# A change to a kernel

A Trainium2 kernel in Tile for eight cores. Each change is traced through the code before it is run; then its result is given, and at the end why.

## The inputs

From the reference program:

~~~python
D_MODEL = 1024
BATCH = 1
SEQ = 512
DEPTH = 2
N_META = 16
N_A = DEPTH // 2
N_B = DEPTH - N_A
N_HEADS = 8
HEAD_DIM = D_MODEL // N_HEADS
D_FF = 2816
CONV_WIDTH = 3
BLOCK = 128
PAD = (-N_META) % BLOCK
LN_EPS = 1e-5
DEEPNORM_ALPHA = (2 * DEPTH) ** 0.25
DEEPNORM_BETA = (8 * DEPTH) ** -0.25
NEG_INF = -1e30
kernel_name = "yoco_shortconv_fox_macaron_deepnorm"
_drawn_inputs = setup_float32
def setup_float32(seed: int = 0) -> dict:
    key = jax.random.key(0)
    ks = jax.random.split(key, 20)
    f32 = jnp.float32
    def nrm(k, shape, scale):
        return jax.random.normal(k, shape, f32) * scale
    d_s = D_MODEL ** -0.5
    f_s = D_FF ** -0.5
    x = nrm(ks[0], (BATCH, SEQ, D_MODEL), 1.0)
    meta = nrm(ks[1], (N_META, D_MODEL), 1.0)
    ffn1_wg = nrm(ks[2], (DEPTH, D_MODEL, D_FF), d_s)
    ffn1_wu = nrm(ks[3], (DEPTH, D_MODEL, D_FF), d_s)
    ffn1_wd = nrm(ks[4], (DEPTH, D_FF, D_MODEL), f_s * DEEPNORM_BETA)
    ffn2_wg = nrm(ks[5], (DEPTH, D_MODEL, D_FF), d_s)
    ffn2_wu = nrm(ks[6], (DEPTH, D_MODEL, D_FF), d_s)
    ffn2_wd = nrm(ks[7], (DEPTH, D_FF, D_MODEL), f_s * DEEPNORM_BETA)
    ln_gain = 1.0 + nrm(ks[8], (DEPTH, 3, D_MODEL), 0.02)
    ln_bias = nrm(ks[9], (DEPTH, 3, D_MODEL), 0.02)
    conv_w_in = nrm(ks[10], (N_A, D_MODEL, 3 * D_MODEL), d_s)
    conv_w = nrm(ks[11], (N_A, CONV_WIDTH, D_MODEL), CONV_WIDTH ** -0.5)
    conv_w_out = nrm(ks[12], (N_A, D_MODEL, D_MODEL), d_s * DEEPNORM_BETA)
    w_k = nrm(ks[13], (D_MODEL, D_MODEL), d_s)
    w_v = nrm(ks[14], (D_MODEL, D_MODEL), d_s * DEEPNORM_BETA)
    w_f = nrm(ks[15], (D_MODEL, N_HEADS), d_s * 0.5)
    kv_w = jnp.concatenate([w_k, w_v, w_f], axis=1)
    f_bias = 3.0 + nrm(ks[16], (N_HEADS,), 0.5)
    attn_w_q = nrm(ks[17], (N_B, D_MODEL, D_MODEL), d_s)
    attn_w_o = nrm(ks[18], (N_B, D_MODEL, D_MODEL), d_s * DEEPNORM_BETA)
    return {"x": x, "meta": meta,
            "ffn1_wg": ffn1_wg, "ffn1_wu": ffn1_wu, "ffn1_wd": ffn1_wd,
            "ffn2_wg": ffn2_wg, "ffn2_wu": ffn2_wu, "ffn2_wd": ffn2_wd,
            "ln_gain": ln_gain, "ln_bias": ln_bias,
            "conv_w_in": conv_w_in, "conv_w": conv_w, "conv_w_out": conv_w_out,
            "kv_w": kv_w, "f_bias": f_bias,
            "attn_w_q": attn_w_q, "attn_w_o": attn_w_o}
def setup_float32(seed=0):
    import zlib
    import numpy as np
    out = dict(_drawn_inputs(seed))
    spreads = {}
    factors = {'meta': 10.935, 'f_bias': 26.624, 'attn_w_q': 2.986}
    for name, (base, spread) in spreads.items():
        noise = np.random.default_rng([zlib.crc32(name.encode()), seed]).standard_normal(out[name].shape)
        drawn = base * np.exp(spread * noise) if base else spread * noise
        out[name] = __import__('jax').numpy.asarray(drawn.astype(out[name].dtype))
    for name, factor in factors.items():
        out[name] = (out[name] * factor).astype(out[name].dtype)
    return out
def setup_inputs():
    return {k: jnp.asarray(v).astype(jnp.bfloat16) for k, v in setup_float32(0).items()}
~~~

## The kernel

This version passes the check below.

~~~python
from concourse import mybir
import concourse.bass as bass
from concourse.masks import make_identity, make_causal_mask
CORES = ("core_a", "core_b", "hbm")
def input_shard_spec():
    return {
        "ffn1_wg": (None, None, CORES),
        "ffn1_wu": (None, None, CORES),
        "ffn1_wd": (None, CORES, None),
        "ffn2_wg": (None, None, CORES),
        "ffn2_wu": (None, None, CORES),
        "ffn2_wd": (None, CORES, None),
        "conv_w": (None, None, CORES),
        "conv_w_out": (None, CORES, None),
        "attn_w_q": (None, None, CORES),
        "attn_w_o": (None, CORES, None),
        "f_bias": (CORES,),
    }
GROUPS = [list(range(8))]
ALPHA = 4.0 ** 0.25
EPS = 1e-5
FT = ((0, 128), (128, 128), (256, 96))
SEED = -1.8343391965361263e-20
C3, CA, CB, CC = -0.31380043, 2.525840348338506, -1.675495131029699, 2.764005295886142
DG = ((0, 3), (3, 6), (6, 8))
NCH = 4
T0 = (0, 144, 272, 400)
NS = (144, 128, 128, 128)
NT0 = (18, 16, 16, 16)
KT = [(0, 16), (16, 144), (144, 272), (272, 400), (400, 528)]
BANKS = {"mm": 5, "ln": 2, "tr": 1}
LOAD_START = 15.0
LOAD_DUTY = 0.42
WARM = 0.0
NSEMS = 12
def PS(li, c):
    return (li, c) != (5, 3)
def RS(li, c):
    return False
def PR(li, c):
    return -(li * 4 + c)
class Plan:
    COLL = (0.65, 0.35)
    def __init__(self):
        self.ops = []
        self.last_w = {}
        self.readers = {}
        self.cur = 0
    def bank(self, kind):
        return {"kind": kind, "ops": [], "tile": None}
    def op(self, eng, dur, fn, r=(), w=(), b=(), prio=None, table=None, release=0.0, kind=None):
        i = len(self.ops)
        deps = set()
        for k in r:
            deps |= self.last_w.get(k, set())
            self.readers.setdefault(k, set()).add(i)
        for k in w:
            deps |= self.last_w.get(k, set()) | self.readers.get(k, set())
            self.last_w[k] = {i}
            self.readers[k] = set()
        deps.discard(i)
        for x in b:
            x["ops"].append(i)
        engs = (eng,) if isinstance(eng, str) else eng
        self.ops.append(dict(i=i, engs=engs, dur=dur, fn=fn, deps=deps, b=b, prio=self.cur if prio is None else prio, table=table, release=release, kind=kind, w=list(w)))
        return i
    @staticmethod
    def lat(a, e, b):
        if a["kind"] == "coll":
            return Plan.COLL[1]
        if a["kind"] == "rs":
            return 2.9
        if a["kind"] == "load":
            return 1.0
        if b["kind"] == "rs":
            return 0.25
        pre = Plan.COLL[0] if b["kind"] == "coll" else 0.15
        if e == "PE":
            return 0.0 if "PE" in b["engs"] else 0.2
        return pre
    def schedule(self):
        ops = self.ops
        n = len(ops)
        succ = [[] for _ in range(n)]
        for o in ops:
            for d in o["deps"]:
                succ[d].append(o["i"])
        tail = [0.0] * n
        for o in reversed(ops):
            i = o["i"]
            tail[i] = o["dur"] + max([Plan.lat(o, o["engs"][0], ops[s]) + tail[s] for s in succ[i]], default=0.0)
        pending = [len(o["deps"]) for o in ops]
        ready = [o["release"] for o in ops]
        free = {"PE": 0.0, "DVE": 0.0, "ACT": 0.0, "POOL": 0.0, "DMA": 0.0, "NET": 0.0}
        table = None
        slots = {k: [0.0] * c for k, c in BANKS.items()}
        left = {}
        cand = set(o["i"] for o in ops if not o["deps"])
        end = [0.0] * n
        start = [0.0] * n
        placed = [None] * n
        def alloc_at(o):
            t = 0.0
            for x in o["b"]:
                if "slot" not in x:
                    f = [s for s in slots[x["kind"]] if s is not None]
                    if not f:
                        return None
                    t = max(t, min(f))
            return t
        done = 0
        while done < n:
            opts = []
            for i in cand:
                o = ops[i]
                a = alloc_at(o)
                if a is None:
                    continue
                for e in o["engs"]:
                    t = max(ready[i], free[e], a)
                    opts.append((t, e, i))
            assert opts, "no operation can run"
            t0 = min(t for t, _, _ in opts)
            best = min((x for x in opts if x[0] <= t0 + 1e-9), key=lambda x: (-ops[x[2]]["prio"], -tail[x[2]], x[2]))
            t, e, i = best
            o = ops[i]
            cand.discard(i)
            dur = o["dur"]
            if e == "ACT" and o["table"] is not None and table not in o["table"]:
                table = o["table"][0]
                dur += 1.3
            for x in o["b"]:
                if "slot" not in x:
                    s = min((s for s in range(len(slots[x["kind"]])) if slots[x["kind"]][s] is not None), key=lambda s: slots[x["kind"]][s])
                    x["slot"] = s
                    slots[x["kind"]][s] = None
                    x["left"] = len(x["ops"])
                    x["end"] = 0.0
            start[i], end[i], placed[i] = t, t + dur, e
            free[e] = t + dur
            for x in o["b"]:
                x["left"] -= 1
                x["end"] = max(x["end"], t + dur + 0.2)
                if x["left"] == 0:
                    slots[x["kind"]][x["slot"]] = x["end"]
            for s in succ[i]:
                pending[s] -= 1
                ready[s] = max(ready[s], end[i] + Plan.lat(o, e, ops[s]))
                if pending[s] == 0:
                    cand.add(s)
            done += 1
        self.start, self.end, self.placed = start, end, placed
        return sorted(range(n), key=lambda i: (start[i], i))
def kernel(tc, ins, outs):
    nc = tc.nc
    bf = mybir.dt.bfloat16
    f32 = mybir.dt.float32
    i32 = mybir.dt.int32
    A = mybir.ActivationFunctionType
    Op = mybir.AluOpType
    X = mybir.AxisListType.X
    V = nc.vector
    S = nc.scalar
    G = nc.gpsimd
    out = outs[0]
    class PE:
        last = None
        def matmul(self, *a, **k):
            self.last = nc.tensor.matmul(*a, **k)
        def transpose(self, *a, **k):
            self.last = nc.tensor.transpose(*a, **k)
    T = PE()
    SYNC = mybir.DependencyInfo(mybir.DependencyClass.Sync, mybir.DependencyReason.DATA)
    RSQ = (
        (3, 2, SEED, 2, Op.mult, Op.mult, ("r",), "r2"),
        (4, 3, SEED, 1, Op.mult, Op.mult, ("r2", "v"), "w"),
        (6, 4, CB, 4, Op.add, Op.mult, ("w",), "q"),
        (7, 4, -CA, 2, Op.add, Op.mult, ("w", "r"), "f"),
        (5, 6, CC, 7, Op.add, Op.mult, ("q", "f"), "rs"),
    )
    P = Plan()
    op = P.op
    def mmt(n, cols):
        return n * max(0.027, cols * 0.000514)
    def vt_(cols, rate=0.96):
        return 0.065 + cols / rate / 1000
    with (
        tc.tile_pool(name="w", bufs=1) as wp,
        tc.tile_pool(name="act", bufs=1) as ap,
        tc.tile_pool(name="ps", bufs=1, space=bass.MemoryType.PSUM) as pp,
    ):
        made = {}
        def at(shape, dt, name):
            if name not in made:
                made[name] = ap.tile(shape, dt, name=name)
            return made[name]
        banks = {k: [pp.tile([128, 8, 128], bf, name=f"tr{i}") if k == "tr" else pp.tile([128, 512], f32, name=f"{k}{i}") for i in range(c)]
                 for k, c in BANKS.items()}
        def B(x):
            return banks[x["kind"]][x["slot"]]
        pid = nc.sync.partition_id()
        pidg = nc.gpsimd.partition_id()
        def evac(dst, src, eng):
            if eng == "ACT":
                S.copy(dst, src)
            else:
                V.tensor_copy(dst, src)
        EV = ("ACT", "DVE")
        load_clock = [0.0]
        def load(key, us, dst, src, late=True):
            rel = 1.2
            if late:
                rel = LOAD_START + load_clock[0] / LOAD_DUTY
                load_clock[0] += us
            i = op("DMA", us, lambda e: nc.sync.dma_start(out=dst(), in_=src()), w=[key], kind="load", release=rel)
            P.ops[i]["prio"] = -100 - i / 1000
            P.ops[i]["late"] = late
        xs = wp.tile([128, 4, 1024], bf, name="xs")
        xm = wp.tile([16, 1024], bf, name="xm")
        lnp_raw = wp.tile([48, 2, 128], bf, name="lnp_raw")
        cw_raw = wp.tile([128, 3], bf, name="cw_raw")
        fb_raw = wp.tile([128, 1], bf, name="fb_raw")
        W = {}
        def load_w(name, l, cols, late=True, key=None):
            t = wp.tile([128, 8, cols], bf, name=f"{name}_{l}")
            src = lambda: ins[name][l].rearrange("(k p) f -> p k f", p=128)
            n = 2 if cols > 128 else 1
            for a in range(n):
                ks = slice(a * 8 // n, (a + 1) * 8 // n)
                load((name, l, a), cols * 8 / 1310 / n, lambda ks=ks: t[:, ks], lambda ks=ks: src()[:, ks], late)
            return t, [(name, l, a) for a in range(n)]
        def load_wd(name, l, late=True):
            t = wp.tile([128, 3, 1024], bf, name=f"{name}_{l}")
            load((name, l, 0), 1.58, lambda: t[:, 0:2], lambda: ins[name][l, 0:256].rearrange("(k p) d -> p k d", p=128), late)
            load((name, l, 1), 0.6, lambda: t[0:96, 2], lambda: ins[name][l, 256:352], late)
            return t, [(name, l, 0), (name, l, 1)]
        def load_cols(name, src, offs, tot):
            t = wp.tile([128, 8, tot], bf, name=name)
            b = 0
            for i, (o, n) in enumerate(offs):
                load((name, i), 1.46 if n > 1 else 0.45, lambda b=b, n=n: t[:, :, b:b + n],
                     lambda o=o, n=n: src.rearrange("(k p) c -> p k c", p=128)[:, :, bass.ds(pid * n + o, n)])
                b += n
            return t, [(name, i) for i in range(len(offs))]
        def load_row(name):
            t = wp.tile([128, 1024], bf, name="r_" + name)
            load((name, 0), 0.8, lambda: t[:], lambda: ins[name][0])
            return t, [(name, 0)]
        def xload(c):
            load(("xs", c), 0.78, lambda: xs[:, c], lambda: ins["x"][0, c * 128:(c + 1) * 128], False)
        load(("xm",), 0.09, lambda: xm[:], lambda: ins["meta"][:, :], False)
        xload(0)
        W["g", 0, 1] = load_w("ffn1_wg", 0, 352, False)
        xload(1)
        W["u", 0, 1] = load_w("ffn1_wu", 0, 352, False)
        load(("lnp0",), 0.07, lambda: lnp_raw[:, 0], lambda: ins["ln_gain"][:, :, :].rearrange("l s (k p) -> (l s k) p", p=128), False)
        load(("lnp1",), 0.07, lambda: lnp_raw[:, 1], lambda: ins["ln_bias"][:, :, :].rearrange("l s (k p) -> (l s k) p", p=128), False)
        xload(2)
        W["d", 0, 1] = load_wd("ffn1_wd", 0, False)
        xload(3)
        load(("cw_raw",), 0.17, lambda: cw_raw[:], lambda: ins["conv_w"][0].rearrange("j c -> c j"), False)
        load(("fb_raw",), 0.06, lambda: fb_raw[:], lambda: ins["f_bias"][None, :].to_broadcast([128, 1]), False)
        wcin, wcin_k = load_cols("wcin", ins["conv_w_in"][0], ((1024, 128), (2048, 128), (0, 128)), 384)
        wcout, wcout_k = load_row("conv_w_out")
        for s in ("g", "u"):
            W[s, 0, 2] = load_w("ffn2_w" + s, 0, 352)
        W["d", 0, 2] = load_wd("ffn2_wd", 0)
        wkv, wkv_k = load_cols("wkv", ins["kv_w"], ((0, 128), (1024, 128), (2048, 1)), 257)
        for s in ("g", "u"):
            W[s, 1, 1] = load_w("ffn1_w" + s, 1, 352)
        W["d", 1, 1] = load_wd("ffn1_wd", 1)
        wq, wq_k = load_w("attn_w_q", 0, 128)
        wo, wo_k = load_row("attn_w_o")
        for s in ("g", "u"):
            W[s, 1, 2] = load_w("ffn2_w" + s, 1, 352)
        W["d", 1, 2] = load_wd("ffn2_wd", 1)
        ident = wp.tile([128, 128], bf, name="ident")
        make_identity(nc, ident[:])
        onesd = wp.tile([128, 128], bf, name="onesd")
        V.memset(onesd[:], 1.0 / 1024)
        gexp = wp.tile([128, 2, 48, 18], bf, name="gexp")
        cdiag = wp.tile([128, 3, 128], bf, name="cdiag")
        cmask = wp.tile([128, 128], bf, name="cmask")
        utri = wp.tile([128, 128], f32, name="utri")
        onesf = wp.tile([128, 128], f32, name="onesf")
        ones3 = wp.tile([3, 128], bf, name="ones3")
        fg = wp.tile([128, 6, 5], f32, name="fg")
        pre = wp.tile([128, 6], f32, name="pre")
        fc = wp.tile([128, 5, 3], bf, name="fc")
        fb = wp.tile([128, 1], f32, name="fb")
        ubuf = wp.tile([128, 2 + 528], bf, name="ubuf")
        lng = wp.tile([128, 2, 48], bf, name="lng")
        cw = wp.tile([128, 3], f32, name="cw")
        s5 = wp.tile([1, 1], bf, name="s5")
        kT = wp.tile([128, 528], bf, name="kT")
        vt = wp.tile([128, 5, 128], bf, name="vt")
        ct = wp.tile([3, 528], bf, name="ct")
        op("ACT", 0.06, lambda e: S.activation(s5[0:1, 0:1], ident[0:1, 0:1], A.Silu), w=["s5"], table=("silu",))
        wb = P.bank("mm")
        for _ in range(7):
            op("PE", 0.43, lambda e: [T.matmul(B(wb)[:, 0:128], lhsT=onesd[:], rhs=onesd[:], start=True, stop=True) for _ in range(4)], b=[wb], release=0.8)
        def setup():
            x = P.bank("tr")
            def tr(e):
                for j in range(2):
                    T.transpose(B(x)[:, j, 0:48], lnp_raw[:, j], ident[0:48, 0:48])
            op("PE", 0.15, tr, r=[("lnp0",), ("lnp1",)], w=["lngp"], b=[x])
            op("DVE", 0.2, lambda e: V.tensor_copy(lng[:], B(x)[:, 0:2, 0:48]), r=["lngp"], w=["lng"], b=[x])
            for li in range(6):
                for j in range(2):
                    op("POOL", 0.35, lambda e, j=j, li=li: G.tensor_copy(
                        gexp[:, j, li * 8:(li + 1) * 8], lng[:, j, li * 8:(li + 1) * 8].unsqueeze(2).to_broadcast([128, 8, 18])),
                        r=["lng"], w=[("gexp", j, li)])
                if li == 0:
                    op("POOL", 0.2, lambda e: G.tensor_copy(cw[:], cw_raw[:]), r=[("cw_raw",)], w=["cw"])
                    def cd(e):
                        G.memset(ubuf[:, 0:2], 0.0)
                        for j in range(3):
                            G.tensor_scalar(out=cdiag[:, j], in0=ident[:], scalar1=cw[:, j:j + 1], scalar2=None, op0=Op.mult)
                    op("POOL", 1.0, cd, r=["cw"], w=["cdiag"])
            def rest(e):
                make_causal_mask(nc, cmask[:], -1e30)
                G.memset(onesf[:], 1.0)
                G.memset(utri[:], 1.0)
                G.affine_select(out=utri[:], in_=utri[:], compare_op=Op.is_ge, fill=0.0, base=0, pattern=[[1, 128]], channel_multiplier=-1)
                G.memset(ones3[:], 1.0)
                G.memset(fg[:, 0], 1e30)
                G.memset(pre[:, 0:1], 0.0)
                G.tensor_copy(fb[:], fb_raw[:])
            op("POOL", 4.0, rest, r=[("fb_raw",)], w=["consts"])
        def transpose_in(c, dst, parts):
            for src, key, lo, n in parts:
                x = P.bank("tr")
                def tr(e, src=src, n=n, x=x):
                    for k in range(8):
                        T.transpose(B(x)[:, k, 0:n], src[:, k * 128:(k + 1) * 128], ident[0:n, 0:n])
                op("PE", 0.53 if n > 16 else 0.22, tr, r=[key], w=[("trx", c, lo)], b=[x])
                for a in (0, 4):
                    op(EV, vt_(4 * n), lambda e, a=a, lo=lo, n=n, x=x: evac(dst[:, a:a + 4, lo:lo + n], B(x)[:, a:a + 4, 0:n], e),
                       r=[("trx", c, lo)], w=[("h", c, a, lo)], b=[x])
        class Rows:
            def __init__(self, tile, flat, keys, lo=0):
                self.tile, self.flat, self.lo, self.keys = tile, flat, lo, keys
            def rhs(self, k):
                return self.tile[:, k, self.lo:] if self.flat else self.tile[:, :, k, :]
        def mm8(x, lo, n, lhs, h, rows=128):
            def f(e):
                for k in range(8):
                    T.matmul(B(x)[0:rows, lo:lo + n], lhsT=lhs(k), rhs=h.rhs(k), start=(k == 0), stop=(k == 7))
            return f
        def down(c, li, wfn, wk, rhs, rk, ks, N, nt):
            part = at([128, 64 * NT0[c]], bf, f"part{c}")[:, 0:64 * nt].rearrange("p (s k t) -> p s k t", s=8, k=8)
            for gi, (d0, d1) in enumerate(DG):
                x = P.bank("mm")
                def mm(e, d0=d0, d1=d1, x=x):
                    for d in range(d0, d1):
                        for i, (k, kn) in enumerate(ks):
                            T.matmul(B(x)[:, (d - d0) * N:(d - d0 + 1) * N], lhsT=wfn(k, kn, d), rhs=rhs[0:kn, k], start=(i == 0), stop=(i == len(ks) - 1))
                op("PE", mmt((d1 - d0) * len(ks), N), mm, r=wk + rk, w=[("dn", c, gi)], b=[x])
                op(EV, vt_((d1 - d0) * N), lambda e, d0=d0, d1=d1, x=x: evac(
                    part[:, :, d0:d1].rearrange("p s d t -> p d s t"),
                    B(x)[:, 0:(d1 - d0) * N].rearrange("p (d s t) -> p d s t", s=8, t=nt), e),
                    r=[("dn", c, gi)], w=[("part", c, gi)], b=[x])
            return part
        def ffn(c, li, l, s, h, N, nt):
            P.cur = PR(li, c)
            (wg, wgk), (wu, wuk), (wd, wdk) = W["g", l, s], W["u", l, s], W["d", l, s]
            act = at([128, 3, N], bf, f"act{c}_{N}")
            sg = at([128, 3, N], bf, f"sg{c}_{N}")
            th = at([128, 3, N], f32, f"th{c % 2}") if l == 1 else None
            for w, wk, nm in ((wg, wgk, "g"), (wu, wuk, "u")):
                x = P.bank("mm")
                for i, (f0, fn) in enumerate(FT):
                    op("PE", mmt(8, N), mm8(x, i * N, N, lambda k, w=w, f0=f0, fn=fn: w[:, k, f0:f0 + fn], h, fn),
                       r=wk + h.keys, w=[("p" + nm, c, i)], b=[x])
                for pi, (p, a, b) in enumerate(((128, 0, 2), (96, 2, 3))):
                    cols = (b - a) * N
                    pk = [("p" + nm, c, i) for i in range(a, b)]
                    src = lambda x=x, p=p, a=a, b=b: B(x)[0:p, a * N:b * N]
                    fl = lambda t, p=p, a=a, b=b: t[0:p, a:b].rearrange("p a n -> p (a n)")
                    if nm == "u":
                        op("DVE", vt_(cols), lambda e, src=src, fl=fl: V.scalar_tensor_tensor(
                            out=fl(act), in0=fl(sg), scalar=0.5 if l == 0 else 0.25, in1=src(), op0=Op.mult, op1=Op.mult),
                            r=pk + [("sg", c, pi)], w=[("act", c, pi)], b=[x])
                    elif l == 0:
                        op("ACT", 0.06 + cols / 1200, lambda e, src=src, fl=fl: S.activation(fl(sg), src(), A.Silu),
                           r=pk, w=[("sg", c, pi)], b=[x], table=("silu",))
                    else:
                        op("ACT", 0.06 + cols / 1200, lambda e, src=src, fl=fl: S.activation(fl(th), src(), A.Tanh, scale=0.5),
                           r=pk, w=[("th", c % 2, pi)], b=[x], table=("silu", "exp"))
                        op("DVE", vt_(cols), lambda e, src=src, fl=fl: V.scalar_tensor_tensor(
                            out=fl(sg), in0=fl(th), scalar=1.0, in1=src(), op0=Op.add, op1=Op.mult),
                            r=pk + [("th", c % 2, pi)], w=[("sg", c, pi)], b=[x])
            return down(c, li, lambda k, kn, d: wd[0:kn, k, d * 128:(d + 1) * 128], wdk, act, [("act", c, 0), ("act", c, 1)],
                        [(i, fn) for i, (_, fn) in enumerate(FT)], N, nt)
        def exchange(c, nt, dst, src, r, w, tile, part=None, **pat):
            sem = sems[2 * c + ("repeat" in pat)]
            rs = "reduce" in pat
            def go(e):
                inc = cc.remote_dma_broadcast_einops(dst(), src(), remote_sem=sem, **pat)
                cc.wait_inc(sem, inc, acquire=[tile[:]], acquire_for_writing=[part] if rs else [])
            if not rs:
                op("DMA", 0.82 if nt == 18 else 0.73, go, r=r, w=w, kind="coll")
                return
            told = sems[8 + c]
            word = FLAGS[c]
            def tell(e):
                inc = cc.remote_dma_broadcast_einops(word[:, :, :], part[:, 0, 0, 0:1], remote_sem=told, repeat="R p f -> S p R f")
                cc.wait_inc(told, inc, acquire=[word[:], part])
            op("DMA", 0.05, tell, r=r, w=[("word", c)], kind="coll")
            op("NET", 0.05, go, r=r + [("word", c)], w=w + r, kind="rs")
        def reduce_ln(c, li, part, nt, hres, hk, final=False):
            n = 8 * nt
            yy = at([128, 8, 2, nt], bf, f"yy{c}_{nt}")
            y = yy[:, :, 0]
            x = P.bank("ln")
            pk = [("part", c, g) for g in range(3)]
            if RS(li, c):
                recv = RSUM[c]
                exchange(c, nt, lambda: recv[:, 0:n], lambda: part.rearrange("p s k t -> p (s k t)"), pk, [("rsum", c)], recv, part,
                         reduce="R p (S f) -> S p f", op=Op.add)
                op("DVE", vt_(n), lambda e: V.scalar_tensor_tensor(
                    out=y, in0=hres, scalar=ALPHA, in1=recv[:, 0:n].rearrange("p (k t) -> p k t", k=8), op0=Op.mult, op1=Op.add),
                   r=[("rsum", c), hk], w=[("y", c)])
            else:
                recv = RECV[c]
                exchange(c, nt, lambda: recv[:, :, 0:n], lambda: part.rearrange("p s k t -> p s (k t)"), pk, [("recv", c)], recv,
                         rearrange="R p S f -> S p R f")
                m = 8
                if PS(li, c):
                    m = 4
                    op("DVE", vt_(4 * n, 1.92), lambda e: V.tensor_tensor(out=recv[:, 0:4, 0:n], in0=recv[:, 0:4, 0:n], in1=recv[:, 4:8, 0:n], op=Op.add),
                       r=[("recv", c)], w=[("recv", c)])
                def sm8(e):
                    for r in range(m):
                        T.matmul(B(x)[:, 0:n], lhsT=ident[:], rhs=recv[:, r, 0:n], start=(r == 0), stop=(r == m - 1))
                op("PE", mmt(m, n), sm8, r=[("recv", c)], w=[("sum", c)], b=[x])
                op("DVE", vt_(n), lambda e: V.scalar_tensor_tensor(
                    out=y, in0=hres, scalar=ALPHA, in1=B(x)[:, 0:n].rearrange("p (k t) -> p k t", k=8), op0=Op.mult, op1=Op.add),
                   r=[("sum", c), hk], w=[("y", c)], b=[x])
            def sq(e):
                if e == "ACT":
                    S.activation(yy[:, :, 1], y, A.Square)
                else:
                    V.tensor_tensor(out=yy[:, :, 1], in0=y, in1=y, op=Op.mult)
            op(("DVE", "ACT"), vt_(n, 1.9), sq, r=[("y", c)], w=[("y2", c)])
            st = lambda a, b: B(x)[:, 160 + a * nt:160 + b * nt]
            def stats(e):
                for k in range(8):
                    T.matmul(st(0, 2), lhsT=onesd[:], rhs=yy[:, k].rearrange("p a t -> p (a t)"), start=(k == 0), stop=(k == 7))
            op("PE", mmt(8, 2 * nt), stats, r=[("y", c), ("y2", c)], w=[("st", c)], b=[x])
            sm = at([128, 8, nt], f32, f"sm{c}_{nt}")
            bc = lambda a: a.unsqueeze(1).to_broadcast([128, 8, nt])
            z = at([128, 2, 8, nt], bf, f"z{c}_{nt}")
            gk = lambda j: gexp[:, j, li * 8:(li + 1) * 8, 0:nt]
            K = lambda *a: [("lnk", c) + (i,) for i in a]
            op("ACT", 0.07, lambda e: S.activation(sm[:, 0], st(0, 1), A.Square), r=[("st", c)], w=K("m2"), b=[x])
            op("DVE", 0.09, lambda e: V.scalar_tensor_tensor(out=sm[:, 1], in0=st(1, 2), scalar=EPS, in1=sm[:, 0], op0=Op.add, op1=Op.subtract),
               r=[("st", c)] + K("m2"), w=K("v"), b=[x])
            op("DVE", vt_(n), lambda e: V.tensor_tensor(out=z[:, 0], in0=y, in1=bc(st(0, 1)), op=Op.subtract), r=[("st", c), ("y", c)], w=K("z0"), b=[x])
            op("DVE", 0.085, lambda e: V.tensor_scalar(out=sm[:, 2].bitcast(i32), in0=sm[:, 1].bitcast(i32), scalar1=1, scalar2=-1,
                                                      op0=Op.logical_shift_right, op1=Op.bitwise_xor), r=K("v"), w=K("r"))
            op("DVE", vt_(n, 1.9), lambda e: V.tensor_tensor(out=z[:, 1], in0=z[:, 0], in1=gk(0), op=Op.mult), r=K("z0") + [("gexp", 0, li)], w=K("z1"))
            for o_, a, sc, b, p0, p1, rr, ww in RSQ:
                op("DVE", 0.09, lambda e, o_=o_, a=a, sc=sc, b=b, p0=p0, p1=p1: V.scalar_tensor_tensor(
                    out=sm[:, o_], in0=sm[:, a], scalar=sc, in1=sm[:, b], op0=p0, op1=p1), r=K(*rr), w=K(ww))
            zr = at([128, 8, nt], bf, f"zr{c}_{nt}")
            op("DVE", vt_(n), lambda e: V.scalar_tensor_tensor(out=zr[:], in0=bc(sm[:, 5]), scalar=SEED * C3, in1=z[:, 1], op0=Op.mult, op1=Op.mult),
               r=K("rs", "z1"), w=K("zr"))
            if not final:
                hs = at([128, 8, nt], bf, f"hs{c}_{li % 2}_{nt}")
                op("DVE", vt_(n, 1.9), lambda e: V.tensor_tensor(out=hs[:], in0=zr[:], in1=gk(1), op=Op.add),
                   r=K("zr") + [("gexp", 1, li)], w=[("hs", c, li % 2)])
                return hs
            o = at([128, nt, 4, 2], bf, f"of{c}")
            op("DVE", vt_(n), lambda e: V.tensor_tensor(out=o[:].rearrange("p t k j -> p (k j) t"), in0=zr[:], in1=gk(1), op=Op.add),
               r=K("zr") + [("gexp", 1, li)], w=[("o", c)])
            return o
        def gather(c, li, hs, nt, flat=False):
            if flat:
                hT = HFLAT[c]
                dst, pat = hT[:].rearrange("p k (r t) -> p k r t", r=8), "R p k t -> S p k R t"
                key = ("hF", c)
            else:
                hT = HT[c, li % 2]
                dst, pat = hT[:, :, :, 0:nt], "R p k t -> S p R k t"
                key = ("hT", c, li % 2)
            exchange(c, nt, lambda: dst, lambda: hs[:], [("hs", c, li % 2)], [key], hT, repeat=pat)
            return Rows(hT if flat or nt == NT0[c] else hT[:, :, :, 0:nt], flat, [key])
        def conv(c, li, h, N, nt):
            P.cur = PR(li, c)
            t0 = T0[c]
            sb = at([128, 2, N], bf, f"cv{c}")
            xs_ = [P.bank("mm") for _ in range(3)]
            for j in range(3):
                op("PE", mmt(8, N), mm8(xs_[j], 0, N, lambda k, j=j: wcin[:, k, j * 128:(j + 1) * 128], h), r=[wcin_k[j]] + h.keys, w=[("cp", c, j)], b=[xs_[j]])
                if j == 1:
                    op("DVE", vt_(N), lambda e: V.tensor_tensor(out=ubuf[:, 2 + t0:2 + t0 + N], in0=sb[:, 0], in1=B(xs_[1])[:, 0:N], op=Op.mult),
                       r=[("cs", c, 0), ("cp", c, 1)], w=[("ub", c)], b=[xs_[1]])
                else:
                    op(EV, vt_(N), lambda e, j=j: evac(sb[:, j // 2], B(xs_[j])[:, 0:N], e), r=[("cp", c, j)], w=[("cs", c, j // 2)], b=[xs_[j]])
            x = P.bank("mm")
            def taps(e):
                for j in range(3):
                    T.matmul(B(x)[:, 0:N], lhsT=cdiag[:, j], rhs=ubuf[:, t0 + j:t0 + j + N], start=(j == 0), stop=(j == 2))
            op("PE", mmt(3, N), taps, r=["cdiag", ("ub", c)] + ([("ub", c - 1)] if c else []), w=[("cy", c)], b=[x])
            zc = at([128, 1, N], bf, f"zc{c}")
            op("DVE", vt_(N), lambda e: V.tensor_tensor(out=zc[:, 0], in0=sb[:, 1], in1=B(x)[:, 0:N], op=Op.mult), r=[("cs", c, 1), ("cy", c)], w=[("zc", c)], b=[x])
            return down(c, li, lambda k, kn, d: wcout[:, d * 128:(d + 1) * 128], wcout_k, zc, [("zc", c)], [(0, 128)], N, nt)
        def kv(c, h, N):
            P.cur = PR(2.6, c)
            x = P.bank("mm")
            op("PE", mmt(8, N), mm8(x, 0, N, lambda k: wkv[:, k, 0:128], h), r=[wkv_k[0]] + h.keys, w=[("pk", c)], b=[x])
            op(EV, vt_(N), lambda e: evac(kT[:, T0[c]:T0[c] + N], B(x)[:, 0:N], e), r=[("pk", c)], w=[("kT", c)], b=[x])
            tiles = [(0, 0, 16), (1, 16, 144)] if c == 0 else [(c + 1, 0, 128)]
            for j, a, b in tiles:
                y = P.bank("mm")
                def mm(e, a=a, b=b, y=y):
                    for k in range(8):
                        T.matmul(B(y)[0:b - a, 0:129], lhsT=h.tile[:, k, a:b], rhs=wkv[:, k, 128:257], start=(k == 0), stop=(k == 7))
                op("PE", mmt(8, 129), mm, r=wkv_k[1:] + h.keys, w=[("pv", j)], b=[y])
                op("DVE", 0.07, lambda e, a=a, b=b, j=j, y=y: V.tensor_scalar(
                    out=fg[0:b - a, 0, j:j + 1], in0=B(y)[0:b - a, 128:129], scalar1=fb[0:b - a, 0:1], scalar2=None, op0=Op.add),
                   r=[("pv", j), "consts"], w=[("fcol", j)], b=[y])
                op(EV, vt_(128), lambda e, a=a, b=b, j=j, y=y: evac(vt[0:b - a, j], B(y)[0:b - a, 0:128], e), r=[("pv", j)], w=[("vt", j)], b=[y])
        def forget(j0, j1):
            n = j1 - j0
            t = fg[:, :, j0:j1]
            x, y = P.bank("mm"), P.bank("tr")
            F = lambda *a: [("f", i, j0) for i in a]
            op("DVE", 0.08, lambda e: V.scalar_tensor_tensor(out=t[:, 1], in0=t[:, 0], scalar=-1.0, in1=t[:, 0], op0=Op.mult, op1=Op.max),
               r=[("fcol", j) for j in range(j0, j1)], w=F(1))
            op("ACT", 0.1, lambda e: S.activation(t[:, 2], t[:, 1], A.Exp, scale=-1.0), r=F(1), w=F(2), table=("exp",))
            def y0(e):
                V.tensor_scalar(out=t[:, 3], in0=t[:, 2], scalar1=-0.306852819, scalar2=1.0, op0=Op.mult, op1=Op.add)
                V.tensor_tensor(out=t[:, 3], in0=t[:, 3], in1=t[:, 2], op=Op.mult)
            op("DVE", 0.3, y0, r=F(2), w=F(3))
            op("ACT", 0.1, lambda e: S.activation(t[:, 1], t[:, 3], A.Exp), r=F(3), w=F(1, 8), table=("exp",))
            def halley(e):
                V.scalar_tensor_tensor(out=t[:, 4], in0=t[:, 2], scalar=1.0, in1=t[:, 1], op0=Op.add, op1=Op.subtract)
                V.scalar_tensor_tensor(out=t[:, 5], in0=t[:, 2], scalar=1.0, in1=t[:, 1], op0=Op.add, op1=Op.add)
                V.reciprocal(t[:, 5], t[:, 5])
                V.scalar_tensor_tensor(out=t[:, 3], in0=t[:, 0], scalar=0.0, in1=t[:, 3], op0=Op.min, op1=Op.subtract)
                V.scalar_tensor_tensor(out=t[:, 4], in0=t[:, 4], scalar=-2.0, in1=t[:, 5], op0=Op.mult, op1=Op.mult)
                V.tensor_tensor(out=t[:, 4], in0=t[:, 4], in1=t[:, 3], op=Op.add)
            op("DVE", 1.1, halley, r=F(2, 3, 8), w=F(4))
            op("DVE", 0.08, lambda e: V.tensor_tensor_scan(out=pre[:, j0 + 1:j1 + 1], data0=onesf[:, 0:n], data1=t[:, 4], initial=pre[:, j0:j0 + 1], op0=Op.mult, op1=Op.add),
               r=F(4) + ["consts", ("pre", j0)], w=[("pre", j1)])
            def cum(e):
                T.matmul(B(x)[:, j0:j1], lhsT=utri[:], rhs=t[:, 4], start=True, stop=False)
                T.matmul(B(x)[:, j0:j1], lhsT=onesf[:], rhs=pre[:, j0:j1], start=False, stop=True)
            op("PE", 0.5, cum, r=["consts", ("pre", j1)] + F(4), w=F(5), b=[x])
            def chain(e):
                ps = B(x)[:, j0:j1]
                V.tensor_scalar(out=fc[:, j0:j1, 0], in0=ps, scalar1=-1.0, scalar2=None, op0=Op.mult)
                V.scalar_tensor_tensor(out=t[:, 5], in0=ps, scalar=-1.0, in1=fc[:, j0:j1, 0], op0=Op.mult, op1=Op.subtract)
                V.tensor_copy(fc[:, j0:j1, 1], t[:, 5])
                V.tensor_tensor(out=fc[:, j0:j1, 2], in0=t[:, 5], in1=fc[:, j0:j1, 1], op=Op.subtract)
            op("DVE", 0.8, chain, r=F(5), w=F(6), b=[x])
            def tr(e):
                for j in range(j0, j1):
                    T.transpose(B(y)[0:3, j - j0], fc[:, j], ident[:])
            op("PE", 0.07 * n, tr, r=F(6), w=F(7), b=[y])
            def out_(e):
                a = j0
                if j0 == 0:
                    V.tensor_copy(ct[:, 0:16], B(y)[0:3, 0, 0:16])
                    a = 1
                V.tensor_copy(ct[:, KT[a][0]:KT[j1 - 1][1]].rearrange("p (j t) -> p j t", t=128), B(y)[0:3, a - j0:n])
            op("DVE", vt_(128 * n) + (0.08 if j0 == 0 else 0), out_, r=F(7), w=[("ct", j) for j in range(j0, j1)], b=[y])
        def attn(c, li, h, nt):
            P.cur = PR(li, c)
            N = 128
            x = P.bank("mm")
            op("PE", mmt(8, N), mm8(x, 0, N, lambda k: wq[:, k], h), r=wq_k + h.keys, w=[("pq", c)], b=[x])
            qT = at([128, N], bf, f"qT{c}")
            op("ACT", 0.17, lambda e: S.mul(qT[:], B(x)[:, 0:N], 128.0 ** -0.5), r=[("pq", c)], w=[("qT", c)], b=[x])
            nj = c + 2
            nk = KT[nj - 1][1]
            groups = [list(range(nj))] if c < 3 else [[0, 1, 2], [3, 4]]
            sm = at([128, 8], f32, f"am{c}")
            p = at([128, 528], bf, f"p{c}")
            scs = []
            for gi, js in enumerate(groups):
                sc = P.bank("mm")
                lo, hi = KT[js[0]][0], KT[js[-1]][1]
                def score(e, sc=sc, lo=lo, hi=hi, js=js):
                    T.matmul(B(sc)[:, 0:hi - lo], lhsT=qT[:], rhs=kT[:, lo:hi], start=True, stop=False, skip_group_check=True)
                    T.matmul(B(sc)[:, 0:hi - lo], lhsT=ones3[:], rhs=ct[:, lo:hi], start=False, stop=js[-1] != nj - 1, skip_group_check=True)
                    if js[-1] == nj - 1:
                        T.matmul(B(sc)[:, hi - lo - 128:hi - lo], lhsT=ident[:], rhs=cmask[:], start=False, stop=True, skip_group_check=True)
                op("PE", mmt(1, 2 * (hi - lo)) + 0.27, score, r=[("qT", c), "consts"] + [("ct", j) for j in js] + [("kT", max(0, j - 1)) for j in js], w=[("sc", c, gi)], b=[sc])
                op("DVE", vt_(hi - lo), lambda e, sc=sc, lo=lo, hi=hi, gi=gi: V.tensor_reduce(
                    out=sm[:, gi:gi + 1], in_=B(sc)[:, 0:hi - lo], axis=X, op=Op.max, negate=True), r=[("sc", c, gi)], w=[("mx", c, gi)], b=[sc])
                scs.append((sc, lo, hi))
            two = len(groups) == 2
            mk = [("mx", c, 0)]
            if two:
                op("DVE", 0.07, lambda e: V.tensor_tensor(out=sm[:, 2:3], in0=sm[:, 0:1], in1=sm[:, 1:2], op=Op.min), r=[("mx", c, 0), ("mx", c, 1)], w=[("mx", c, 2)])
                mk = [("mx", c, 2)]
            nmax = sm[:, 2:3] if two else sm[:, 0:1]
            for gi, (sc, lo, hi) in enumerate(scs):
                op("ACT", 0.1 + (hi - lo) / 1200, lambda e, sc=sc, lo=lo, hi=hi, gi=gi: S.activation(
                    p[:, lo:hi], B(sc)[:, 0:hi - lo], A.Exp, bias=nmax, accum_out=sm[:, 3 + gi:4 + gi]), r=mk + [("sc", c, gi)], w=[("p", c, gi)], b=[sc], table=("exp",))
            pk = [("p", c, gi) for gi in range(len(groups))]
            def norm(e):
                if two:
                    V.tensor_tensor(out=sm[:, 5:6], in0=sm[:, 3:4], in1=sm[:, 4:5], op=Op.add)
                V.reciprocal(sm[:, 6:7], sm[:, 5:6] if two else sm[:, 3:4])
                V.tensor_scalar(out=p[:, 0:nk], in0=p[:, 0:nk], scalar1=sm[:, 6:7], scalar2=None, op0=Op.mult)
            op("DVE", 0.75 if two else 0.5, norm, r=pk, w=[("pn", c)])
            t = P.bank("tr")
            pT = at([128, 5, 128], bf, f"pT{c}")
            def tr(e):
                for j in range(nj):
                    a, b = KT[j]
                    T.transpose(B(t)[0:b - a, j], p[:, a:b], ident[:])
            op("PE", mmt(nj, 128) + 0.2, tr, r=[("pn", c)], w=[("pt", c)], b=[t])
            op("ACT", 0.17, lambda e: S.copy(pT[0:16, 0], B(t)[0:16, 0]), r=[("pt", c)], w=[("pT", c, 0)], b=[t])
            op("DVE", vt_(128 * (nj - 1)), lambda e: V.tensor_copy(pT[:, 1:nj], B(t)[:, 1:nj]), r=[("pt", c)], w=[("pT", c, 1)], b=[t])
            po = P.bank("mm")
            def pv(e):
                for j in range(nj):
                    kn = KT[j][1] - KT[j][0]
                    T.matmul(B(po)[:, 0:128], lhsT=vt[0:kn, j], rhs=pT[0:kn, j], start=(j == 0), stop=(j == nj - 1))
            op("PE", mmt(nj, 128) + 0.2, pv, r=[("pT", c, 0), ("pT", c, 1)] + [("vt", j) for j in range(nj)], w=[("po", c)], b=[po])
            oT = at([128, 1, N], bf, f"oT{c}")
            op(EV, vt_(128), lambda e: evac(oT[:, 0], B(po)[:, 0:128], e), r=[("po", c)], w=[("oT", c)], b=[po])
            return down(c, li, lambda k, kn, d: wo[:, d * 128:(d + 1) * 128], wo_k, oT, [("oT", c)], [(0, 128)], N, nt)
        def emit(c, o):
            t = P.bank("tr")
            def tr(e):
                for j in range(2):
                    T.transpose(B(t)[0:64, j], o[:, :, :, j].rearrange("p t k -> p (t k)"), ident[:])
            op("PE", 0.13, tr, r=[("o", c)], w=[("ot", c)], b=[t])
            osb = at([64, 2, 128], bf, f"osb{c}")
            op(EV, vt_(256), lambda e: evac(osb[:], B(t)[0:64, 0:2], e), r=[("ot", c)], w=[("osb", c)], b=[t])
            od = OD[c]
            odv = od[0:64].rearrange("p k n -> p (k n)")[:, 0:2048].rearrange("p (r f) -> p r f", r=8)
            exchange(c, 16, lambda: odv, lambda: osb[:].rearrange("p j f -> p (j f)"), [("osb", c)], [("od", c)], od, repeat="R p f -> S p R f")
            outs_.append(lambda e: nc.sync.dma_start(
                out=out[0, c * 128:(c + 1) * 128].rearrange("(r t) (k f) -> (t k) r f", r=8, k=4), in_=odv))
        CS = range(NCH)
        RECV = [wp.tile([128, 8, 8 * NT0[c]], bf, name=f"recv{c}") for c in CS]
        HT = {(c, j): wp.tile([128, 8, 8, NT0[c]], bf, name=f"hT{c}_{j}") for c in CS for j in range(2)}
        HFLAT = [wp.tile([128, 8, NS[c]], bf, name=f"hF{c}") for c in CS]
        OD = [W["g", 0, 1][0], W["u", 0, 1][0], W["g", 0, 2][0], W["u", 0, 2][0]]
        RSUM = [wp.tile([128, 8 * NT0[c]], bf, name=f"rsum{c}") for c in CS]
        outs_ = []
        h = [None] * NCH
        hs = [None] * NCH
        FLAGS = [wp.tile([128, 8, 1], bf, name=f"word{c}") for c in CS]
        shared = [t[:] for t in OD + RECV + RSUM + FLAGS + list(HT.values()) + HFLAT]
        parts_ = [at([128, 64 * NT0[c]], bf, f"part{c}")[:] for c in CS]
        with tc.collective(replica_groups=GROUPS, shared_outs=shared, shared_ins=parts_, sems=NSEMS) as cc:
            sems = list(cc.sems)
            setup()
            for c in CS:
                P.cur = PR(0, c)
                t = HFLAT[c]
                lo = NS[c] - 128
                parts = [(xs[:, c], ("xs", c), lo, 128)]
                if c == 0:
                    parts.insert(0, (xm[:], ("xm",), 0, 16))
                transpose_in(c, t, parts)
                keys = [("h", c, a, p[2]) for p in parts for a in (0, 4)]
                h[c] = Rows(t, True, keys)
                nt = NT0[c]
                r0 = at([128, 8, nt], bf, f"hs{c}_1_{nt}")
                op("POOL", 0.4, lambda e, t=t, r0=r0, nt=nt: G.tensor_copy(r0[:], t[:, :, bass.ds(pidg * nt, nt)]), r=keys, w=[("hs", c, 1)])
                part = ffn(c, 0, 0, 1, h[c], NS[c], nt)
                hs[c] = reduce_ln(c, 0, part, nt, r0[:], ("hs", c, 1))
                h[c] = gather(c, 0, hs[c], nt)
            for c in CS:
                part = conv(c, 1, h[c], NS[c], NT0[c])
                hs[c] = reduce_ln(c, 1, part, NT0[c], hs[c][:], ("hs", c, 0))
                h[c] = gather(c, 1, hs[c], NT0[c])
            for c in CS:
                part = ffn(c, 2, 0, 2, h[c], NS[c], NT0[c])
                hs[c] = reduce_ln(c, 2, part, NT0[c], hs[c][:], ("hs", c, 1))
                h[c] = gather(c, 2, hs[c], NT0[c], flat=True)
            for c in CS:
                kv(c, h[c], NS[c])
                if c == 0:
                    r0 = at([128, 8, 16], bf, "hs0_2_16")
                    op("POOL", 0.4, lambda e, r0=r0: G.tensor_copy(r0[:], HFLAT[0][:, :, bass.ds(pidg * 16 + 16, 16)]), r=[("hF", 0)], w=[("hs", 0, 2)])
                    hres, hk = r0, ("hs", 0, 2)
                else:
                    hres, hk = hs[c], ("hs", c, 0)
                if c == 1:
                    forget(0, 3)
                elif c == 3:
                    forget(3, 5)
                hx = Rows(h[c].tile, True, h[c].keys, 16 if c == 0 else 0)
                part = ffn(c, 3, 1, 1, hx, 128, 16)
                hs[c] = reduce_ln(c, 3, part, 16, hres[:], hk)
                h[c] = gather(c, 3, hs[c], 16)
            for c in CS:
                part = attn(c, 4, h[c], 16)
                hs[c] = reduce_ln(c, 4, part, 16, hs[c][:], ("hs", c, 1))
                h[c] = gather(c, 4, hs[c], 16)
            for c in CS:
                part = ffn(c, 5, 1, 2, h[c], 128, 16)
                o = reduce_ln(c, 5, part, 16, hs[c][:], ("hs", c, 0), final=True)
                emit(c, o)
            for c, f in enumerate(outs_):
                i = op("DMA", 0.8, f, r=[("od", c)] + ([("sum", 3)] if c < 3 else []), kind="out")
                P.ops[i]["late"] = c < 3
            order = P.schedule()
            posts = sorted((max(0.0, P.start[i] - 1.4) if P.ops[i].get("late") and P.ops[i]["kind"] == "load" else P.start[i], i) for i in order)
            pe = [i for i in order if P.placed[i] == "PE"]
            fill = {}
            for a, b in zip(pe, pe[1:]):
                gap = P.start[b] - P.end[a]
                if gap > 0.2 and P.ops[a]["prio"] > PR(5, 3) - 0.5 and P.start[a] > 8:
                    fill[a] = min(int((gap - 0.1) * WARM / 0.066), 40)
            ET = mybir.EngineType
            with tc.manual_schedule(engines={ET.PE, ET.DVE, ET.Activation, ET.SP}):
                for _, i in posts:
                    o = P.ops[i]
                    r = o["fn"](P.placed[i])
                    for _ in range(fill.get(i, 0)):
                        T.matmul(banks["ln"][0][:, 256:384], lhsT=ident[:], rhs=ident[:], start=True, stop=True, skip_group_check=True)
                    if o.get("late") and T.last is not None:
                        tc.add_manual_dep(r.ins, T.last.ins.name, SYNC, reason="weights stay out of the way of exchanges")
~~~

## The check

Each version is built for the chip and then run in the instruction-level simulator with its race detector on. The run must end, and the outputs must be finite and agree with the reference within bounds. A version can fail by a data race, a semaphore race, a deadlock, NaN or inf, wrong values, a read of memory that it has not written, or a refusal by the build. The simulator fills memory that was never written with NaN and refuses most reads of bytes that still belong to an earlier tile. Tile gives a tile its slot at its first write; tiles of one tag take their slots in the order in which the code first writes them, while other ready work may be reordered; a deadlock over slots is found when the kernel is built. The race detector takes semaphore waits and drains, with what follows from them, as order. Queue order serves between TensorE's matmuls and transposes, except in the row-tile case below; on another engine it does not order a compute instruction's write after an earlier compute instruction's read, whatever the distance. It also counts as data races, when nothing orders them, two engines on one PSUM bank and 32-partition quadrant, reads included; two matmuls from different row tiles of one tiling mode into one bank and quadrant; and two Pool instructions in which different Q7 cores both read or both write the same 16 partitions, the cores being counted from each operand's start partition. A wait on an engine's compute instruction covers its earlier compute instructions. Most reads of SBUF or PSUM bytes last written under another tensor's name are refused, padding included.

## Change 1, to the kernel above

~~~diff
--- before.py
+++ after.py
@@ -32,11 +32,11 @@
 LOAD_START = 15.0
 LOAD_DUTY = 0.42
 WARM = 0.0
-NSEMS = 12
+NSEMS = 38
 def PS(li, c):
-    return (li, c) != (5, 3)
+    return False
 def RS(li, c):
-    return False
+    return li in (0, 2, 3, 5) and (li, c) != (5, 3)
 def PR(li, c):
     return -(li * 4 + c)
 class Plan:
@@ -402,10 +402,11 @@
             if not rs:
                 op("DMA", 0.82 if nt == 18 else 0.73, go, r=r, w=w, kind="coll")
                 return
-            told = sems[8 + c]
+            told = sems.pop()
+            sem = sems.pop()
             word = FLAGS[c]
             def tell(e):
-                inc = cc.remote_dma_broadcast_einops(word[:, :, :], part[:, 0, 0, 0:1], remote_sem=told, repeat="R p f -> S p R f")
+                inc = cc.remote_dma_broadcast_einops(word[:], part[0:16, 0, :, 0], remote_sem=told, repeat="R p f -> S p R f")
                 cc.wait_inc(told, inc, acquire=[word[:], part])
             op("DMA", 0.05, tell, r=r, w=[("word", c)], kind="coll")
             op("NET", 0.05, go, r=r + [("word", c)], w=w + r, kind="rs")
@@ -649,7 +650,7 @@
         outs_ = []
         h = [None] * NCH
         hs = [None] * NCH
-        FLAGS = [wp.tile([128, 8, 1], bf, name=f"word{c}") for c in CS]
+        FLAGS = [wp.tile([16, 8, 8], bf, name=f"word{c}") for c in CS]
         shared = [t[:] for t in OD + RECV + RSUM + FLAGS + list(HT.values()) + HFLAT]
         parts_ = [at([128, 64 * NT0[c]], bf, f"part{c}")[:] for c in CS]
         with tc.collective(replica_groups=GROUPS, shared_outs=shared, shared_ins=parts_, sems=NSEMS) as cc:
~~~

### Trace

1. The diff, in order.
 - `NSEMS` goes from 12 to 38, so `cc.sems` is longer.
 - `PS` becomes False everywhere. The DVE pair-add on `recv` goes, and `sm8` runs with m = 8.
 - `RS` becomes true for li in 0, 2, 3, 5 except (5,3), which switches on `RSUM[c]`, `word{c}` and the tell/go pair.
 - `told` and `sem` come from `sems.pop()` in the reduce path.
 - The tell sends `part[0:16, 0, :, 0]` into `word[:]`, now `[16, 8, 8]`.

2. Semaphore count. `RS` holds for 4·4 − 1 = 15 calls with two pops each, so 30. Indices 37 down to 8 go; 38 − 30 = 8 remain. The fixed use `sems[2 * c + ("repeat" in pat)]` reaches at most 2·3 + 1 = 7. First trip, (0,0): told 37, sem 36. Last, (5,2): told 9, sem 8. `emit(3)` uses `sems[7]`, which still exists. No popped semaphore serves twice, so no wait there can be met by another layer's increment. 38 is well under the core's 256.

3. Can the kept semaphores 0..7 be incremented early? `sems[2c+1]` serves gather 0, then gather 1, 2 and so on. A peer's gather at li = 2 needs its reduced sum, whose go follows the wait on every core's word. This core's word for li = 2 follows its `part`, computed from the h that its wait on gather 1 delivered. The earlier wait is therefore already passed. `sems[2c]` now serves only li 1, 4 and (5,3), with such handshakes between, or for (5,3) gather 4. Closed.

4. Tell shapes. `part` is `[128, 8, 8, nt]`; `part[0:16, 0, :, 0]` is `[16, 8]`, matching `R p f` with p = 16, f = 8. `S p R f` gives `[16, 8, 8]`, matching `word`. The source steps nt elements of 2 bytes: slow descriptors, but addresses stay inside the row (7·18 = 126 of 1152 at c = 0). Partitions come from dim 0 alone.

5. Does the tell wait for all of `part`? The evacuations cover k 0–2, 3–5 and 6–7, each over all 128 partitions and all s. The slice names k = 0..7 on partitions 0–15, so it overlaps all three writes and takes a dependency on each. The old slice named only k = 0. The word therefore means the whole `part` is ready.

6. Go after tell. `cc.wait_inc(told, inc, acquire=[word[:], part])` precedes go, whose source is `part`; the acquire on that tile orders it. The plan key `("word", c)` also places it later. The lowering of `reduce=` is not printed.

7. Reuse of memory.
 - `part{c}`: li = 1 evacuation follows gather 0 from every core, each after its own sum arrived; `acquire_for_writing=[part]` adds the local wait.
 - `RSUM[c]`: read into y at li = 0; any li = 2 write follows this core's li = 2 word, which follows that y.
 - `word{c}`: a rank's li = 2 write follows gathers from cores that had already waited for its li = 0 word. Nothing reads it otherwise.
 - `HT[c,1]`: written at li = 1, read by ffn li = 2, rewritten by gather 3 after the li = 3 words. Ordered.

8. Are sum bytes written before y reads them? `recv[:, 0:n]` is the go's destination with n = 8·nt: 144 at (0,0), 128 at (3,0). The acquire names `tile[:]`, and the tile is used under its own name.

9. PSUM and lookups. In the RS branch bank x is first used by `stats` at column 160, with start on k = 0; no sum needs to survive. In the other branch the eight matmuls read `recv[:, 0..7]`, all written by the exchange; y reads the sum under a dependency. The outputs' `("sum", 3)` resolves because (5,3) stays off RS and writes it.

10. Deadlock? All cores trace one order. On an in-order queue a go waits only for tells, which precede it everywhere and depend on earlier work alone. No cycle appears, including with late loads tied to an already traced PE instruction.

11. Values. The eight-way sum may be rounded to bf16 in `RSUM`, where PSUM kept fp32. The halved pair-add in bf16 was tolerated before; `part` is already bf16, and a LayerNorm follows. Some extra error, probably modest. Space: four words of 128 B plus 1056 B of RSUM; small against the room left.

12. Weighing. No certain fault was found. The riskiest new access is the go's read of every core's `part`, closed by the tell over all k and the wait on a private `told`. Residual risk lies in the unprinted reduce lowering and bf16 accumulation. The forecast is a pass.

Verdict before the run: it passes the check (chance of passing: 73 in 100).

### Result

The version passed the check.

## Why change 1 passed

A near version failed with a data race:

~~~text
concourse.bass_interp.WorkerRaceCondition: Worker process crashed during simulation: 1 (exit code 1), 2 (exit code 1), 3 (exit code 1), 4 (exit code 1), 5 (exit code 1), 6 (exit code 1), 7 (exit code 1), 8 (exit code 1)
Worker 1 raised bass_rust.RaceCondition: Multi-core race on part0_185: prior op issued by core 0, current op issued by core 2 (detected on core 0)
READ(part0_185) without proper synchronization with prior op WRITE(part0_185) which is core 0 Activation instruction #10, but this READ is only synchronized with core 0 Activation instructions through #9.
[cut]
~~~

From that version to this one:

~~~diff
--- before.py
+++ after.py
@@ -407,5 +407,5 @@
             word = FLAGS[c]
             def tell(e):
-                inc = cc.remote_dma_broadcast_einops(word[:, :, :], part[:, 0, 0, 0:1], remote_sem=told, repeat="R p f -> S p R f")
+                inc = cc.remote_dma_broadcast_einops(word[:], part[0:16, 0, :, 0], remote_sem=told, repeat="R p f -> S p R f")
                 cc.wait_inc(told, inc, acquire=[word[:], part])
             op("DMA", 0.05, tell, r=r, w=[("word", c)], kind="coll")
@@ -651,5 +651,5 @@
         h = [None] * NCH
         hs = [None] * NCH
-        FLAGS = [wp.tile([128, 8, 1], bf, name=f"word{c}") for c in CS]
+        FLAGS = [wp.tile([16, 8, 8], bf, name=f"word{c}") for c in CS]
         shared = [t[:] for t in OD + RECV + RSUM + FLAGS + list(HT.values()) + HFLAT]
         parts_ = [at([128, 64 * NT0[c]], bf, f"part{c}")[:] for c in CS]
~~~

The likeliest place to break was the pull in `go`. A broadcast with `reduce=` is a read: each core fetches its slice from all eight `part` tiles, so a peer must know that the whole remote `part` is written.

The only news of that is the `tell`. `cc.wait_inc(told, inc, acquire=[word[:], part])` makes this core's `go`, which touches `part`, wait for the peers' tells. A tell vouches only for the writes that its engine had waited for by then, of `part` here those overlapping its source, and for what follows from those waits, such as what came before them on the same engines.

The near version sent `part[:, 0, 0, 0:1]`, which is k = 0 alone. `DG = ((0, 3), (3, 6), (6, 8))` gives three evacuations, so that tell waited only for the first. The message fits: core 2's READ of `part0_185` on core 0 was synchronized with core 0's Activation through #9, and WRITE #10 was not covered. #10 is likely the evacuation of k 3–5 or 6–7; the message does not say which.

`part[0:16, 0, :, 0]` takes every k, so it overlaps all three evacuations, and the tell follows them all. `word` became `[16, 8, 8]` to match. The rule comes from the code's slices and the message. In the starting kernel the old tell line stood unused, because `RS` returned False.

On a chip. No chip run of this version is shown, and a pass in the simulator leaves that open.

The trace in hindsight. Step 5 decided it: the new slice overlaps all three evacuations, "The old slice named only k = 0." Step 6 adds the wait that holds `go`.

False: step 10, "a go waits only for tells". `go` also writes `recv`, so at li = 2 it waits for the li = 0 read into y and for the li = 0 count that acquires `tile[:]`. Both lie earlier, so no cycle follows.

Step 8 is thin: the count it leans on tells of the cores' reads of this core's source, not the arrival of its own sum; what orders y after the pull is not printed. Step 9's reason for `("sum", 3)` is loose: li 1 and 4 write that key too, so it would resolve in any case, and keeping (5,3) off `RS` only makes it the last layer's sum.

Recounted and right: 15 calls, 30 pops, indices 37 to 8, offset 126 of 1152, 1056 B. Steps 6 and 12 leave the reduce lowering open; the pass settles that and step 11's rounding in the simulator only.

To carry over. Where a small message tells peers that a tile may be pulled, check that the message's source overlaps every write that fills the tile, since one corner waits only for the write that covers it.
